# A change to a kernel

A Trainium2 kernel in Tile for eight cores. Each change is traced through the code before it is run; then its result is given, and at the end why.

## The inputs

From the reference program:

~~~python
D_MODEL = 1024
BATCH = 1
SEQ = 256
DEPTH = 2
GRID_W = 64
CTX_LEN = 256
N_MOD = 9
D_FF = 2816
N_BRANCH = 4
BRANCH_WIDTH = D_MODEL // 2
GLA_HEADS = 4
GLA_DV = BRANCH_WIDTH // GLA_HEADS
GLA_DK = GLA_DV // 2
GLA_RANK = 16
GLA_NORMALIZER = 16.0
GLA_CHUNK = 64
SGU_GROUPS = 4
SGU_GC = BRANCH_WIDTH // SGU_GROUPS
SGU_CHUNK = 128
FNET_GROUPS = 4
FNET_GC = BRANCH_WIDTH // FNET_GROUPS
CONV_TAPS = 3
EPS = 1e-6
IN_SIZES = (GLA_HEADS * GLA_DK, GLA_HEADS * GLA_DK, BRANCH_WIDTH, BRANCH_WIDTH, 2 * GLA_RANK,
            BRANCH_WIDTH, BRANCH_WIDTH, BRANCH_WIDTH, BRANCH_WIDTH, BRANCH_WIDTH, BRANCH_WIDTH)
COL_Q = GLA_HEADS * GLA_DK
COL_K = 2 * GLA_HEADS * GLA_DK
COL_V = COL_K + BRANCH_WIDTH
COL_R = COL_V + BRANCH_WIDTH
COL_A = COL_R + 2 * GLA_RANK
IN_WIDTH = COL_A + 6 * BRANCH_WIDTH
kernel_name = 'hybrid_gla_sgu_fnet_conv_dit_block'
_drawn_inputs = setup_float32
def setup_float32(seed: int = 0) -> dict:
    key = jax.random.key(0)
    ks = jax.random.split(key, 22)
    def nrm(k, shape, scale):
        return scale * jax.random.normal(k, shape, jnp.float32)
    return {
        'x': nrm(ks[0], (BATCH, SEQ, D_MODEL), 1.0),
        'c': nrm(ks[1], (BATCH, D_MODEL), 1.0),
        'ctx': nrm(ks[2], (BATCH, CTX_LEN, D_MODEL), 1.0),
        'c_ctx': nrm(ks[3], (D_MODEL,), 1.0),
        'w_ada': nrm(ks[4], (DEPTH, D_MODEL, N_MOD * D_MODEL), 0.5 * D_MODEL ** -0.5),
        'b_ada': nrm(ks[5], (DEPTH, N_MOD * D_MODEL), 0.02),
        'g_norm': 1.0 + nrm(ks[6], (DEPTH, 3, D_MODEL), 0.05),
        'w_ff1': nrm(ks[7], (DEPTH, 2, D_MODEL, D_FF), D_MODEL ** -0.5),
        'w_ff3': nrm(ks[8], (DEPTH, 2, D_MODEL, D_FF), D_MODEL ** -0.5),
        'w_ff2': nrm(ks[9], (DEPTH, 2, D_FF, D_MODEL), D_FF ** -0.5),
        'w_in': nrm(ks[10], (DEPTH, D_MODEL, IN_WIDTH), D_MODEL ** -0.5),
        'w_gla_a2': nrm(ks[11], (DEPTH, 2, GLA_RANK, GLA_HEADS * GLA_DK), GLA_RANK ** -0.5),
        'b_gla_a2': 2.0 + nrm(ks[12], (DEPTH, 2, GLA_HEADS * GLA_DK), 0.1),
        'g_gla_norm': 1.0 + nrm(ks[13], (DEPTH, GLA_HEADS, GLA_DV), 0.05),
        'w_sgu': nrm(ks[14], (DEPTH, SGU_GROUPS, SGU_CHUNK, SGU_CHUNK), 0.5 * SGU_CHUNK ** -0.5),
        'b_sgu': 1.0 + nrm(ks[15], (DEPTH, SGU_GROUPS, SGU_CHUNK), 0.1),
        'w_conv': nrm(ks[16], (DEPTH, CONV_TAPS, BRANCH_WIDTH), CONV_TAPS ** -0.5),
        'w_branch': nrm(ks[17], (DEPTH, N_BRANCH, BRANCH_WIDTH, D_MODEL), BRANCH_WIDTH ** -0.5),
        'w_gate': nrm(ks[18], (DEPTH, N_BRANCH, D_MODEL, D_MODEL), D_MODEL ** -0.5),
        'b_gate': nrm(ks[19], (DEPTH, N_BRANCH, D_MODEL), 0.02),
        'w_out': nrm(ks[20], (DEPTH, D_MODEL, D_MODEL), D_MODEL ** -0.5),
        'g_final': 1.0 + nrm(ks[21], (D_MODEL,), 0.05),
    }
def setup_float32(seed=0):
    import zlib
    import numpy as np
    out = dict(_drawn_inputs(seed))
    spreads = {}
    factors = {'b_gla_a2': 53.184, 'g_gla_norm': 7.203, 'b_gate': 8.0, 'w_gla_a2': 8.0, 'b_sgu': 2.702}
    for name, (base, spread) in spreads.items():
        noise = np.random.default_rng([zlib.crc32(name.encode()), seed]).standard_normal(out[name].shape)
        drawn = base * np.exp(spread * noise) if base else spread * noise
        out[name] = jnp.asarray(drawn.astype(out[name].dtype))
    for name, factor in factors.items():
        out[name] = (out[name] * factor).astype(out[name].dtype)
    return out
def setup_inputs():
    return {k: jnp.asarray(v).astype(jnp.bfloat16) for k, v in setup_float32(0).items()}
~~~

## The kernel

This version passes the check below. Parts that the changes do not touch are left out, as marked.

~~~python
import numpy as np
import ml_dtypes
import concourse.bass as bass
from concourse import mybir
BF = mybir.dt.bfloat16
F32 = mybir.dt.float32
ACT = mybir.ActivationFunctionType
ALU = mybir.AluOpType
GROUPS = [list(range(8))]
EPS = 1e-6
LEVELS = (64, 32, 16, 8, 4, 2, 1)
def input_shard_spec():
    eight = ("core_a", "core_b", "hbm")
    return {
        "x": (None, eight, None),
        "ctx": (None, eight, None),
        "w_ff1": (None, None, None, eight),
        "w_ff3": (None, None, None, eight),
        "w_ff2": (None, None, eight, None),
    }
def _constants():
    P = 128
    t = np.arange(P)
    S, T = t[:, None], t[None, :]
# ... lines 25 to 50 left out
        mb=np.concatenate(mb, axis=1),
        masks=np.concatenate(masks, axis=1),
    )
    offs, cols, o = {}, [], 0
    for k, v in parts.items():
        v = np.asarray(v, np.float32)
        offs[k] = (o, o + v.shape[1])
        o += v.shape[1]
        cols.append(v)
    table = np.concatenate(cols, axis=1).astype(ml_dtypes.bfloat16)
    cl = []
    for half in range(2):
        own = half * 128 + t
        other = (1 - half) * 128 + t
        sc = 1.0 / np.sqrt(256.0 * 128.0)
        blocks = []
        for f, sg in ((np.cos, 1.0), (np.sin, -1.0)):
            for src in (own, other):
                blocks.append(sg * sc * f(2 * np.pi * np.outer(src, own) / 256))
        cl.append(np.concatenate(blocks, axis=1))
    cl = np.stack(cl).astype(ml_dtypes.bfloat16)
    vec = np.zeros((2, P, 6), np.float32)
    fwd = (t < 64).astype(np.float32)
    for half in range(2):
        w = np.where(fwd > 0, half, 1 - half)
        vec[half, :, 0] = w
        vec[half, :, 1] = 1 - w
        vec[half, :, 2] = half
        vec[half, :, 3] = 1 - half
        vec[half, :, 4] = 1 - fwd
        vec[half, :, 5] = fwd
    return offs, table, cl, vec
class Plan:
    def __init__(self):
        self.clk = dict(pe=0.0, act=0.0, dve=0.0, pool=0.0)
        self.fin, self.acc, self.tags = {}, {}, {}
        self.coll = {}
        self.loads = []
        self.last = 0.0
    def alloc(self, t, tag, bufs):
        ring = self.tags.setdefault(tag, [])
        n = t.tensor.name
        self.fin[n] = self.acc[n] = 0.0
        if len(ring) >= bufs:
            old = min(ring, key=lambda o: self.acc[o])
            ring.remove(old)
            self.fin[n] = self.acc[n] = self.acc[old] + 0.15
        ring.append(n)
    def when(self, *aps):
        return max([self.fin.get(a.tensor.name, 0.0) for a in aps], default=0.0)
    def op(self, e, cost, outs, ins):
        t = max(self.clk[e], self.when(*outs) - 0.05 if e != "pe" else 0.0, self.when(*ins))
        for o in outs:
            t = max(t, self.fin.get(o.tensor.name, 0.0) if o.tensor.name not in self.wrote else 0.0)
        end = t + cost
        self.clk[e] = end
        vis = end + (0.2 if e == "pe" else 0.14)
        for o in outs:
            self.wrote.add(o.tensor.name)
            self.fin[o.tensor.name] = max(self.fin.get(o.tensor.name, 0.0), vis)
        for a in (*outs, *ins):
            self.acc[a.tensor.name] = max(self.acc.get(a.tensor.name, 0.0), vis)
        self.last = max(self.last, vis)
    wrote = set()
    def exchange(self, dst, src, stream, nbytes):
        t = max(self.when(src) + 0.45, self.coll.get(stream, 0.0) + 0.8)
        end = t + nbytes / 360e3 + 1.0
        self.coll[stream] = end
        self.acc[src.tensor.name] = max(self.acc.get(src.tensor.name, 0.0), end - 0.5)
        self.fin[dst.tensor.name] = self.acc[dst.tensor.name] = end
        self.last = max(self.last, end)
    def load(self, dst, nbytes, depth):
        t = max(self.loads[-1] if self.loads else 0.0, self.loads[-depth] + 2.0 if len(self.loads) >= depth else 0.0)
        end = max(t, self.when(dst) - 2.0) + nbytes / 330e3
        self.loads.append(end)
        self.fin[dst.tensor.name] = end + 2.2
class Modelled:
    def __init__(self, eng, name, plan):
        self.eng, self.name, self.plan = eng, name, plan
    def __getattr__(self, f):
        fn = getattr(self.eng, f)
        def call(*a, **k):
            aps = [v for v in (*a, *k.values()) if hasattr(v, "tensor")]
            outs = [aps[0]] + ([k["accum_out"]] if "accum_out" in k else [])
            ins = [v for v in aps if not any(v is o for o in outs)]
            n = aps[0].free_size()
            if self.name == "pe":
                cost = max(0.027, n * 0.00047 * (4 if aps[1].dtype == F32 else 1))
            elif self.name == "act":
                cost = 0.05 + n * 0.00096
            else:
                cost = 0.065 + n * 0.00104
            self.plan.op(self.name, cost, outs, ins)
            return fn(*a, **k)
        return call
class Tiles:
    def __init__(self, pool, plan, bufs):
        self.pool, self.plan, self.bufs = pool, plan, bufs
    def tile(self, shape, dtype, **k):
        t = self.pool.tile(shape, dtype, **k)
        self.plan.alloc(t, (id(self), k.get("tag") or k["name"]), k.get("bufs") or self.bufs)
        return t
def kernel(tc, ins, outs):
    nc = tc.nc
    plan = Plan()
    V0, A0, SP, PO = nc.vector, nc.scalar, nc.sync, nc.gpsimd
    V, A, PE = Modelled(V0, "dve", plan), Modelled(A0, "act", plan), Modelled(nc.tensor, "pe", plan)
    offs, table, cl_np, vec_np = _constants()
    tab_d = nc.inline_tensor(table, name="k_tab")
    cl_d = nc.inline_tensor(cl_np, name="k_cl")
    vec_d = nc.inline_tensor(vec_np, name="k_vec")
    from contextlib import ExitStack
    es = ExitStack()
    with es:
        cpool = Tiles(es.enter_context(tc.sbuf_pool(name="const", bufs=1)), plan, 1)
        wpool = Tiles(es.enter_context(tc.sbuf_pool(name="wts", bufs=1)), plan, 1)
        apool = Tiles(es.enter_context(tc.sbuf_pool(name="acts", bufs=1)), plan, 1)
        xpool = Tiles(es.enter_context(tc.sbuf_pool(name="xch", bufs=1)), plan, 1)
        ppool = Tiles(es.enter_context(tc.psum_pool(name="ps", bufs=8)), plan, 8)
        es.enter_context(tc.manual_schedule(engines={mybir.EngineType.PE}))
        def ps(shape, dt=F32):
            return ppool.tile(shape, dt, name="ps", tag="ps")
        def allgather(dst, src, stream):
            with tc.collective(replica_groups=GROUPS, shared_outs=[dst], sems=1, stream=stream) as cc:
                (recv,) = cc.sems
                inc = cc.remote_dma_broadcast_einops(dst, src, remote_sem=recv, repeat="R p f -> S p R f")
                cc.wait_inc(recv, inc, acquire=[dst])
            plan.exchange(dst, src, stream, dst.partition_size() * dst.free_size() * (4 if dst.dtype == F32 else 2))
        def alltoall(dst, src, stream):
            with tc.collective(replica_groups=GROUPS, shared_outs=[dst], sems=1, stream=stream) as cc:
                (recv,) = cc.sems
                inc = cc.remote_dma_broadcast_einops(dst, src, remote_sem=recv, rearrange="R p S f -> S p R f")
                cc.wait_inc(recv, inc, acquire=[dst])
            plan.exchange(dst, src, stream, dst.partition_size() * dst.free_size() * (4 if dst.dtype == F32 else 2))
        A0.preload_act_table_set("natural_log_exp_and_others")
        pid = SP.partition_id()
        grp = pid // 2
        half = pid % 2
        bp = pid // 4
        cq = pid % 4
        vpid = V0.partition_id()
        vhalf = vpid % 2
        flow = []
        IN_FLIGHT = 3
        def wload(out, in_, n, free=False):
            kk = out.shape[1]
            step = (kk + n - 1) // n
            for i in range(0, kk, step):
                j = min(kk, i + step)
                ins_ = SP.dma_start(out=out[:, i:j], in_=in_[:, i:j])
                if not free and len(flow) >= IN_FLIGHT:
                    tc.add_manual_dep(
                        ins_.ins, flow[-IN_FLIGHT].ins.name,
                        mybir.DependencyInfo(mybir.DependencyClass.Sync, mybir.DependencyReason.DATA),
                        reason="dma pacing",
                    )
                flow.append(ins_)
                p = out[:, i:j]
                plan.load(out, p.partition_size() * p.free_size() * 2, 99 if free else IN_FLIGHT)
        tab = cpool.tile([128, table.shape[1]], BF, name="tab")
        early = offs["cs"][0]
        def C(k):
            a, b = offs[k]
            return tab[:, a:b]
        crow = cpool.tile([16, 128], BF, name="crow")
        A0.dma_start(out=crow[0:8, :], in_=ins["c"][0, :].rearrange("(k p) -> k p", p=128))
        SP.dma_start(out=crow[8:16, :], in_=ins["c_ctx"].rearrange("(k p) -> k p", p=128))
        A0.dma_start(out=tab[:, :early], in_=tab_d[:, :early])
        xrow = []
        for s, nm in enumerate(("x", "ctx")):
            t = xpool.tile([32, 1024], BF, name="xrow", tag=f"snd{s}")
            A0.dma_start(out=t[:], in_=ins[nm][0])
            xrow.append(t)
        wada = {}
        def load_ada(l, part, n, free=False):
            w = (384, 768)[part]
            t = wada[l, part] = wpool.tile([128, 8, w], BF, name=f"wada{l}{part}", tag=f"wada{part}")
            off = pid * w + (0, 3072)[part]
            wload(t[:], ins["w_ada"][l, :, bass.ds(off, w)].rearrange("(k p) c -> p k c", p=128), n, free)
        load_ada(0, 0, 2, True)
        vra = cpool.tile([128, 128], BF, name="vra")
        A0.dma_start(out=vra[0:72, :], in_=ins["b_ada"][0].rearrange("(r p) -> r p", p=128))
        A0.dma_start(out=vra[72:120, :], in_=ins["g_norm"].rearrange("l n (k p) -> (l n k) p", p=128))
        vrb = cpool.tile([128, 128], BF, name="vrb")
        A0.dma_start(out=vrb[0:72, :], in_=ins["b_ada"][1].rearrange("(r p) -> r p", p=128))
        A0.dma_start(out=vrb[72:80, :], in_=ins["g_final"].rearrange("(k p) -> k p", p=128))
        ffw = {}
        def load_ffn(l, j, free=False):
            a = wpool.tile([128, 8, 352], BF, name="w1", tag="w1", bufs=2)
            b = wpool.tile([128, 8, 352], BF, name="w3", tag="w3", bufs=2)
            c = wpool.tile([128, 3, 1024], BF, name="w2", tag="w2", bufs=2)
            wload(a[:], ins["w_ff1"][l, j].rearrange("(k p) c -> p k c", p=128), 2, free)
            wload(b[:], ins["w_ff3"][l, j].rearrange("(k p) c -> p k c", p=128), 2, free)
            wload(c[:, 0:2, :], ins["w_ff2"][l, j, 0:256, :].rearrange("(k p) c -> p k c", p=128), 2)
            wload(c[0:96, 2:3, :], ins["w_ff2"][l, j, 256:352, :].rearrange("(k p) c -> p k c", p=96), 1)
            ffw[l, j] = (a, b, c)
        load_ffn(0, 0, True)
        vec = cpool.tile([128, 6], F32, name="vec")
        SP.dma_start(out=vec[:], in_=vec_d[bass.ds(half, 1)].rearrange("o p c -> (o p) c"))
        for l in range(2):
            for b in range(2):
                SP.dma_start(
                    out=vrb[80 + 4 * l + 2 * b : 82 + 4 * l + 2 * b, :],
                    in_=ins["b_gate"][l, bass.ds(bp * 2 + b, 1), bass.ds(cq * 256, 256)].rearrange("o (c p) -> (o c) p", p=128),
                )
            SP.dma_start(
                out=vrb[88 + 3 * l : 91 + 3 * l, :], in_=ins["w_conv"][l, :, bass.ds(grp * 128, 128)]
            )
            SP.dma_start(
                out=vrb[94 + l : 95 + l, :], in_=ins["g_gla_norm"][l, bass.ds(grp, 1), :]
            )
        load_ada(0, 1, 4)
        mxw, hold = {}, {}
        def load_mixer(l):
            d = {}
            win = ins["w_in"][l].rearrange("(k p) c -> p k c", p=128)
            d["wty"] = wpool.tile([128, 8, 512], BF, name="wty", tag="wty")
            off = pid * 512 + 512 + ((pid + 6) // 8) * 32
            wload(d["wty"][:], win[:, :, bass.ds(off, 512)], 4)
            d["wqk"] = wpool.tile([128, 8, 128], BF, name="wqk", tag="wqk")
            d["wa"] = wpool.tile([128, 8, 32], BF, name="wa", tag="wa")
            wload(d["wqk"][:, :, 0:64], win[:, :, bass.ds(grp * 64, 64)], 1)
            wload(d["wqk"][:, :, 64:128], win[:, :, bass.ds(grp * 64 + 256, 64)], 1)
            wload(d["wa"][:], win[:, :, 1536:1568], 1)
            if l == 1:
                d["wv"] = wpool.tile([128, 8, 128], BF, name="wv", tag="wv")
                wload(d["wv"][:], win[:, :, bass.ds(grp * 128 + 512, 128)], 1)
            else:
                wload(tab[:, early:].unsqueeze(1)[:, :, 0:1408], tab_d[:, early:early + 1408].rearrange("p (o c) -> p o c", o=1), 1)
                wload(tab[:, early:].unsqueeze(1)[:, :, 1408:2816], tab_d[:, early + 1408:early + 2816].rearrange("p (o c) -> p o c", o=1), 1)
                wload(tab[:, early:].unsqueeze(1)[:, :, 2816:], tab_d[:, early + 2816:].rearrange("p (o c) -> p o c", o=1), 1)
                cl = hold["cl"] = cpool.tile([128, 4, 128], BF, name="cl")
                SP.dma_start(out=cl[:], in_=cl_d[bass.ds(half, 1)].rearrange("o p (b c) -> (o p) b c", b=4))
            d["wa2"] = cpool.tile([128, 128], BF, name=f"wa2_{l}")
            PO.memset(d["wa2"][:], 0.0)
            d["ba2"] = cpool.tile([1, 2, 64], BF, name=f"ba2_{l}")
            for r in range(8):
                o = 32 * (r // 2) + 16 * (r % 2)
                SP.dma_start(
# ... lines 290 to 293 left out
            d["ws"] = cpool.tile([128, 128], BF, name=f"ws_{l}")
            SP.dma_start(out=d["ws"][:], in_=ins["w_sgu"][l, bass.ds(grp, 1)].rearrange("o i j -> (o i) j"))
            d["bs"] = cpool.tile([1, 128], BF, name=f"bs_{l}")
            SP.dma_start(out=d["bs"][:], in_=ins["b_sgu"][l, bass.ds(grp, 1), :])
            d["wg"] = wpool.tile([128, 2, 8, 256], BF, name="wg", tag="wg")
            d["wbr"] = wpool.tile([128, 2, 4, 256], BF, name="wbr", tag="wbr")
# ... lines 300 to 309 left out
            d["wo"] = wpool.tile([128, 2, 1024], BF, name="wo", tag="wo")
            wload(d["wo"][:], ins["w_out"][l, bass.ds(cq * 256, 256), :].rearrange("(k p) c -> p k c", p=128), 2)
            mxw[l] = d
        epsc = cpool.tile([128, 1], F32, name="epsc")
        V.memset(epsc[:], EPS)
        def sig_into(o, x, scale=-1.0, bias=0.0):
            A.activation(o, x, ACT.Exp, scale=scale, bias=bias)
            A.activation(o, o, ACT.Ln, bias=1.0)
            A.activation(o, o, ACT.Exp, scale=-1.0)
        def rsqrt(y, x):
            A.activation(y, x, ACT.Ln, bias=epsc[:])
            A.activation(y, y, ACT.Exp, scale=-0.5)
        pt = ps([128, 16], BF)
        PE.transpose(pt[:], crow[:], C("ident")[0:16, 0:16])
        csg = cpool.tile([128, 16], F32, name="csg")
        sig_into(csg[:], pt[:])
        csp = cpool.tile([128, 8, 2], BF, name="csp")
        V.tensor_tensor(
            csp[:].rearrange("p k s -> p s k"),
            csg[:].rearrange("p (s k) -> p s k", s=2), pt[:].rearrange("p (s k) -> p s k", s=2), ALU.mult,
        )
        sT = []
        for s in range(2):
            pt = ps([128, 8, 32], BF)
            for k in range(8):
                PE.transpose(pt[:, k, :], xrow[s][:, k * 128 : (k + 1) * 128], C("ident")[0:32, 0:32])
            t = cpool.tile([128, 8, 32], F32, name=f"sT{s}")
            V.tensor_copy(t[:], pt[:])
            sT.append(t)
        def vec_t(src, rows, nm):
            p = ps([128, 128], BF)
            PE.transpose(p[:, 0:rows], src[0:rows, :], C("ident")[0:rows, 0:rows])
            t = cpool.tile([128, rows], F32, name=nm)
            V.tensor_copy(t[:], p[:, 0:rows])
            return t
        mod, hT, mods = {}, {}, {}
        def adaln_mm(l, part, ntile):
            w = wada[l, part]
            pt = ps([128, ntile, 2])
            for t in range(ntile):
                for k in range(8):
                    PE.matmul(
                        pt[:, t, :], w[:, k, t * 128 : (t + 1) * 128], csp[:, k, :], start=(k == 0), stop=(k == 7)
                    )
            snd = cpool.tile([128, ntile * 2], F32, name=f"msnd{l}{part}")
            V.tensor_copy(snd[:], pt[:].rearrange("p t s -> p (t s)"))
            rcv = cpool.tile([128, 8, ntile * 2], F32, name=f"mrcv{l}{part}")
            allgather(rcv[:], snd[:], "m")
            return rcv
        def adaln_out(l, part, ntile, rcv, bias):
            m = cpool.tile([128, 8 * ntile, 2], F32, name=f"mod{l}{part}")
            V.tensor_tensor(
                m[:], rcv[:].rearrange("p r (t s) -> p (r t) s", s=2),
                bias.unsqueeze(2).to_broadcast([128, 8 * ntile, 2]), ALU.add,
            )
            mods[l, part] = m
        def mod_scale(l, n, sc):
            a = cpool.tile([128, 8, 2], F32, name=f"A{l}{n}")
            V.scalar_tensor_tensor(
                a[:], sc, 1.0, hold["gnorm"][:, l, n, :].unsqueeze(2).to_broadcast([128, 8, 2]), ALU.add, ALU.mult
            )
            return a
        def mod_first(l):
            m = mods[l, 0]
            g0 = cpool.tile([128, 8, 2], F32, name=f"G{l}0")
            mod[l, 0] = [mod_scale(l, 0, m[:, 8:16, :]), m[:, 0:8, :], g0]
            return g0, m
        def mod_gate(l):
            V.tensor_scalar(mod[l, 0][2][:], mods[l, 0][:, 16:24, :], 0.5, None, ALU.mult)
        def mod_rest(l):
            m = mods[l, 1]
            mod[l, 1] = [mod_scale(l, 1, m[:, 8:16, :]), m[:, 0:8, :], m[:, 16:24, :]]
            g2 = cpool.tile([128, 8, 2], F32, name=f"G{l}2")
            V.tensor_scalar(g2[:], m[:, 40:48, :], 0.5, None, ALU.mult)
            mod[l, 2] = [mod_scale(l, 2, m[:, 32:40, :]), m[:, 24:32, :], g2]
        def bcast(v, s):
            return v[:, :, s : s + 1].to_broadcast([128, 8, 32])
        tasks, events = [], {}
        def spawn(prio, gen, at=0.0):
            tasks.append([prio, len(tasks), gen, at, None])
        def run():
            while tasks:
                now = plan.clk["pe"]
                def ready(t):
                    if isinstance(t[4], str):
                        return max(t[3], events[t[4]]) if t[4] in events else None
                    return t[3]
                cand = [(ready(t), t) for t in tasks]
                cand = [(r, t) for r, t in cand if r is not None]
                assert cand, [t[4] for t in tasks]
                now = max(now, min(r for r, _ in cand))
                t = min((t for r, t in cand if r <= now + SLACK), key=lambda t: (t[0], t[1]))
                t[4] = None
                try:
                    y = next(t[2])
                except StopIteration:
                    tasks.remove(t)
                    continue
                t[3] = 0.0
                if isinstance(y, str):
                    t[4] = y
                elif isinstance(y, int):
                    t[0] = y
                elif y is not None:
                    t[3] = plan.when(*(y if isinstance(y, tuple) else (y,)))
        SLACK = 0.15
        def signal(ev, *aps):
            events[ev] = plan.when(*aps)
        def finish(gen):
            try:
                while True:
                    next(gen)
            except StopIteration as e:
                return e.value
        def rms(s):
            sq = apool.tile([128, 8, 32], BF, name="sq", tag=f"sq{s}")
            A.activation(sq[:], sT[s][:], ACT.Square)
            yield sq
            pm = ps([128, 32])
            for k in range(8):
                PE.matmul(pm[:], C("onesd"), sq[:, k, :], start=(k == 0), stop=(k == 7))
            rstd = apool.tile([128, 32], F32, name="rstd", tag=f"rstd{s}")
            rsqrt(rstd[:], pm[:])
            return rstd[:].unsqueeze(1).to_broadcast([128, 8, 32])
        def t_norm(s, l, n, rstd=None):
            sc, sh = mod[l, n][0], mod[l, n][1]
            xa = apool.tile([128, 8, 32], F32, name="xa", tag=f"xa{s}")
            if rstd is None:
                rstd = yield from rms(s)
            V.tensor_tensor(xa[:], sT[s][:], bcast(sc[:], s), ALU.mult)
            x2 = apool.tile([128, 8, 32], F32, name="x2", tag=f"x2{s}")
            V.tensor_tensor(x2[:], xa[:], rstd, ALU.mult)
            h = apool.tile([128, 8, 32], BF, name="hs", tag=f"hs{s}")
            V.tensor_tensor(h[:], x2[:], bcast(sh, s), ALU.add)
            t = xpool.tile([128, 8, 8, 32], BF, name="hT", tag=f"hT{s}")
            allgather(t[:].rearrange("p r k t -> p r (k t)"), h[:].rearrange("p k t -> p (k t)"), s)
            hT[s] = t
            yield t
        def proj(out, w, s):
            o = out.rearrange("p (r t) -> p r t", t=32)
            for k in range(8):
                PE.matmul(o, w(k), hT[s][:, :, k, :], start=(k == 0), stop=(k == 7))
        def t_tail(s, G, nk, lhs, mov, done=None):
            snd = xpool.tile([128, 8, 8, 32], BF, name="ysnd", tag=f"snd{s}")
            for b in range(4):
                p = ps([128, 2, 256])
                for d in range(2):
                    dt = 2 * b + d
                    for k in range(nk):
                        PE.matmul(p[:, d, :], lhs(k, dt), mov(k), start=(k == 0), stop=(k == nk - 1))
                for d in range(2):
                    dt = 2 * b + d
                    o = snd[:, :, dt, :]
                    i = p[:, d, :].rearrange("p (s t) -> p s t", t=32)
                    g = G[:, dt, s : s + 1]
                    if d == 0:
                        V.tensor_scalar(o, i, g, None, ALU.mult)
                    else:
                        A.activation(o, i, ACT.Copy, scale=g)
                if b < 3:
                    yield
            if done:
                signal(done)
            rcv = xpool.tile([128, 8, 8, 32], BF, name="yrcv", tag=f"rcv{s}", bufs=2)
            alltoall(rcv[:].rearrange("p r d t -> p r (d t)"), snd[:].rearrange("p r d t -> p r (d t)"), s)
            yield rcv
            p = ps([128, 8, 32])
            for r in range(8):
                PE.matmul(p[:], C("ident"), rcv[:, r], start=(r == 0), stop=(r == 7))
            V.tensor_tensor(sT[s][:], sT[s][:], p[:], ALU.add)
            yield sT[s]
        def t_ffn(s, l, j, n, done=None):
            w1, w3, w2 = ffw[l, j]
            yield w1, w3, hT[s]
            gT = apool.tile([128, 3, 256], BF, name="gT", tag=f"gT{s}")
            sp = ((0, 128), (128, 128), (256, 96))
            sas = {}
            for w, m in ((0, 0), (0, 1), (1, 0), (0, 2), (1, 1), (1, 2)):
                m0, mw = sp[m]
                p = ps([128, 256])
                proj(p[0:mw], lambda k: (w1, w3)[w][:, k, m0 : m0 + mw], s)
                if w == 0:
                    sa = sas[m] = apool.tile([128, 256], F32, name="sa", tag=f"sa{s}", bufs=2)
                    sig_into(sa[0:mw], p[0:mw])
                    V.tensor_tensor(sa[0:mw], sa[0:mw], p[0:mw], ALU.mult)
                else:
                    V.tensor_tensor(gT[0:mw, m, :], sas[m][0:mw], p[0:mw], ALU.mult)
                yield (gT, w2) if (w, m) == (1, 2) else None
            kw = (128, 128, 96)
            yield from t_tail(
                s, mod[l, n][2], 3,
                lambda k, dt: w2[0 : kw[k], k, dt * 128 : (dt + 1) * 128],
                lambda k: gT[0 : kw[k], k, :], done,
            )
        def transp(dst, src, rows=128):
            PE.transpose(dst, src, C("ident")[0:rows, 0:rows])
        def t_gla_prep(s, l, natural, g):
            d = mxw[l]
            yield d["wa"], d["wqk"]
            pa = ps([128, 256])
            o = pa[:].rearrange("p (r t) -> p r t", t=32)
            for k in range(8):
                q = k % 4
                PE.matmul(
                    o[32 * q : 32 * q + 32], d["wa"][:, k, :], hT[s][:, :, k, :],
                    start=(k < 4), stop=(k >= 4), skip_group_check=True,
                )
            order = token_order(natural)
            aT = apool.tile([128, 2, 128], BF, name="aT", tag=f"aT{s}")
            for o in range(2):
                V.tensor_copy(aT[:, o, :], pa[:, order[o]])
            yield
            pqk = ps([128, 256])
            proj(pqk[:], lambda k: d["wqk"][:, k, :], s)
            kT = apool.tile([128, 2, 128], BF, name="kT", tag=f"kT{s}")
            qT = apool.tile([128, 128], BF, name="qT", tag=f"qT{s}")
            for o in range(2):
                V.tensor_copy(kT[0:64, o, :], pqk[64:128, order[o]])
            if not natural:
                V.tensor_copy(kT[64:128, 0, :], pqk[64:128, order[0]])
                V.tensor_scalar(qT[0:64, :], pqk[0:64, order[0]], 0.125, None, ALU.mult)
                V.tensor_scalar(qT[64:128, :], pqk[0:64, order[0]], 0.125, None, ALU.mult)
            yield aT
            pl = ps([128, 2, 128])
            for o in range(2):
                PE.matmul(pl[:, o, :], aT[:, o, :], d["wa2"][:], start=True, stop=False)
                PE.matmul(
                    pl[:, o, :], C("ones")[0:1, :], d["ba2"][:].rearrange("o r c -> o (r c)"), start=False, stop=True
                )
            ab = apool.tile([128, 256], F32, name="ab", tag=f"ab{s}")
            plf = pl[:].rearrange("p o c -> p (o c)")
            A.activation(ab[:], plf, ACT.Abs)
            A.activation(ab[:], ab[:], ACT.Exp, scale=-1.0)
            A.activation(ab[:], ab[:], ACT.Ln, bias=1.0)
            gg = apool.tile([128, 256], F32, name="gg", tag=f"gg{s}")
            gh = apool.tile([128, 2, 2, 64], BF, name="gh", tag=f"gh{s}")
            gl = apool.tile([128, 2, 2, 64], BF, name="gl", tag=f"gl{s}")
            ghf = gh[:].rearrange("p o r c -> p (o r c)")
            V.scalar_tensor_tensor(ghf, plf, 0.0, ab[:], ALU.min, ALU.subtract)
            V.scalar_tensor_tensor(gg[:], plf, 0.0, ab[:], ALU.min, ALU.subtract)
            V.tensor_tensor(gl[:].rearrange("p o r c -> p (o r c)"), gg[:], ghf, ALU.subtract)
            pkt = ps([128, 2, 64], BF)
            for o in range(2):
                transp(pkt[:, o, :], kT[0:64, o, :], 64)
            kt = apool.tile([128, 2, 64], BF, name="kt", tag=f"kt{s}")
            V.tensor_copy(kt[:], pkt[:])
            yield gl, gh, kt
            pk = ps([128, 2, 2, 64])
            for r, mk in enumerate(("mkf", "mkb")):
                PE.matmul(pk[:, :, r, :], C(mk), gh[:, :, r, :], start=True, stop=False)
                PE.matmul(pk[:, :, r, :], C(mk), gl[:, :, r, :], start=False, stop=True)
            pt = ps([128, 2])
            for o in range(2):
                PE.matmul(pt[:, o : o + 1], gh[:, o].rearrange("p r c -> p (r c)"), C("ones")[:, 0:1], start=True, stop=False)
                PE.matmul(pt[:, o : o + 1], gl[:, o].rearrange("p r c -> p (r c)"), C("ones")[:, 0:1], start=False, stop=True)
            ek = apool.tile([128, 2, 2, 64], BF, name="ek", tag=f"ek{s}")
            A.activation(ek[:], pk[:], ACT.Exp, scale=1.0 / 16)
            tot = apool.tile([128, 2], F32, name="tot", tag=f"tot{s}")
            V.tensor_copy(tot[:], pt[:])
            kh = apool.tile([128, 2, 2, 64], BF, name="kh", tag=f"kh{s}")
# ... lines 570 to 573 left out
        def t_gla_levels(s, g):
            E = apool.tile([128, 8, 128], BF, name="E", tag=f"E{s}")
# ... lines 576 to 588 left out
            Q = apool.tile([128, 8, 128], BF, name="Q", tag=f"Q{s}")
            K = apool.tile([128, 7, 128], BF, name="K", tag=f"K{s}")
# ... lines 591 to 594 left out
        def local_v(s, l, order):
# ... lines 596 to 598 left out
            vf = apool.tile([128, 2, 128], BF, name="vf", tag="vf")
# ... lines 600 to 605 left out
            vt = apool.tile([128, 2, 128], BF, name="vt", tag=f"vt{s}")
# ... lines 607 to 609 left out
        def token_order(natural):
            if natural:
                return [slice(0, 128), slice(128, 256)]
            return [bass.ds(vhalf * 128, 128), bass.ds((1 - vhalf) * 128, 128)]
        def final_state(l, kv_own, kv_oth, tot, ci):
            tt = apool.tile([128, 2], F32, name="tt", tag="tt")
            V.tensor_tensor(tt[:, 0:1], tot[:, 1:2], vec[:, ci + 1 : ci + 2], ALU.mult)
            V.tensor_tensor(tt[:, 1:2], tot[:, 0:1], vec[:, ci : ci + 1], ALU.mult)
            te = apool.tile([128, 2], F32, name="te", tag="te")
            A.activation(te[:], tt[:], ACT.Exp, scale=1.0 / 16)
            s1 = apool.tile([128, 128], F32, name="s1", tag="s1")
            V.tensor_scalar(s1[:], kv_own, te[:, 0:1], None, ALU.mult)
            s0 = cpool.tile([128, 128], F32, name=f"s0_{l}")
            V.scalar_tensor_tensor(s0[:], kv_oth, te[:, 1:2], s1[:], ALU.mult, ALU.add)
            hold["s0", l] = s0
            signal(f"state{l}", s0)
        def t_ctx_state(l):
            g = {}
            vt = yield from local_v(1, l, token_order(True))
            yield from t_gla_prep(1, l, True, g)
            pkv = ps([128, 2, 128])
            for o in range(2):
                PE.matmul(pkv[:, o, :], g["kh"][:, o].rearrange("p r c -> p (r c)"), vt[:, o, :], start=True, stop=True)
            final_state(l, pkv[:, 0, :], pkv[:, 1, :], g["tot"], 4)
            yield
        def t_front(s, l, x):
            d = mxw[l]
            yield d["wty"], hT[s]
            snd = xpool.tile([128, 4, 2, 256], BF, name="psnd", tag=f"snd{s}")
# ... lines 639 to 646 left out
            rcv = xpool.tile([128, 8, 2, 128], BF, name="prcv", tag=f"rcv{s}", bufs=2)
# ... lines 648 to 653 left out
        def t_gates(s, l, x):
            d = mxw[l]
            th = apool.tile([128, 2, 2, 256], BF, name="th", tag=f"th{s}")
            x["th"] = th
            yield d["wg"], hT[s]
            for b in range(2):
                for ct in range(2):
# ... lines 661 to 663 left out
                    e = apool.tile([128, 256], F32, name="ge", tag="ge", bufs=2)
# ... lines 665 to 669 left out
        def t_gla(s, l, x):
# ... lines 671 to 674 left out
            Si = apool.tile([128, 128], BF, name="Si", tag=f"Si{s}")
            yield from t_gla_levels(s, g)
            Q, K = g["Q"], g["K"]
            MA = apool.tile([128, 15, 128], BF, name="MA", tag=f"MA{s}")
# ... lines 679 to 696 left out
            if s == 1:
# ... lines 698 to 700 left out
                vt = apool.tile([128, 2, 128], BF, name="vt", tag="vt1")
# ... lines 702 to 708 left out
            else:
                pv = ps([128, 128], BF)
                transp(pv[:], rcv[:, 0, 1, :])
                vo = apool.tile([128, 128], BF, name="vo", tag="vo")
# ... lines 713 to 715 left out
                vt = apool.tile([128, 1, 128], BF, name="vt", tag="vt0")
# ... lines 717 to 720 left out
                kvo = apool.tile([128, 128], F32, name="kvo", tag="kvo")
                V.tensor_copy(kvo[:], pkv[:])
                te = apool.tile([128, 1], F32, name="tex", tag="tex")
                A.activation(te[:], tot[:, 1:2], ACT.Exp, scale=1.0 / 16)
            rt = apool.tile([128, 128], F32, name="rt", tag=f"rt{s}")
            sig_into(rt[:], rcv[:, 1, 0, :])
            sr = apool.tile([128, 128], F32, name="sr", tag=f"sr{s}")
            V.tensor_tensor(sr[:], rt[:], rcv[:, 1, 0, :], ALU.mult)
            yield
            if s == 0:
                yield f"state{l}"
                s0 = hold["s0", l]
                t1 = apool.tile([128, 128], F32, name="sm1", tag="sm1")
# ... lines 734 to 741 left out
            ss = apool.tile([128, 1], F32, name="oss", tag=f"oss{s}")
            sq = apool.tile([128, 128], F32, name="osq", tag=f"osq{s}")
            A.activation(sq[:], po[:], ACT.Square, scale=128.0 ** -0.5, accum_out=ss[:])
            rs = apool.tile([128, 1], F32, name="ors", tag=f"ors{s}")
            rsqrt(rs[:], ss[:])
            on = apool.tile([128, 128], BF, name="on", tag=f"on{s}")
# ... lines 748 to 755 left out
        def t_rest(s, l, x):
# ... lines 757 to 762 left out
            zr = apool.tile([128, 128], F32, name="zr", tag=f"zr{s}")
            A.copy(zr[:], pz[:])
            st = apool.tile([128, 6], F32, name="bst", tag=f"bst{s}")
            V.bn_stats(st[:], zr[:])
            ag = apool.tile([128, 2], F32, name="bag", tag=f"bag{s}")
            V.bn_aggr(ag[:], st[:])
            rv = apool.tile([128, 1], F32, name="brv", tag=f"brv{s}")
            rsqrt(rv[:], ag[:, 1:2])
            z = apool.tile([128, 128], BF, name="z", tag=f"z{s}")
# ... lines 772 to 775 left out
            xc = apool.tile([128, 2, 256], BF, name="xc", tag=f"xc{s}")
            A.copy(xc[:], px[:])
            cw = hold["wconv"]
            if s == 0:
                zp = apool.tile([128, 2, 66], BF, name="zp0", tag=f"zp0{s}")
# ... lines 781 to 785 left out
            else:
                zp = apool.tile([128, 1, 130], BF, name="zp1", tag=f"zp1{s}")
# ... lines 788 to 797 left out
            y = apool.tile(shp, F32, name="cy", tag=f"cy{s}")
# ... lines 799 to 821 left out
        def t_back(s, l, x, done):
# ... lines 823 to 825 left out
            yield x["ev"] + "o"
            snd = xpool.tile([128, 2, 4, 256], BF, name="bsnd", tag=f"snd{s}")
            for b in (1, 0):
                V.tensor_copy(
                    snd[:, b], br[:, 2 * b : 2 * b + 2, :].rearrange("p b t -> p (b t)").unsqueeze(1).to_broadcast([128, 4, 256])
                )
            rcv = xpool.tile([128, 8, 2, 128], BF, name="brcv", tag=f"rcv{s}", bufs=2)
            alltoall(
                rcv[:].rearrange("p r b t -> p r (b t)"), snd[:].rearrange("p b q t -> p (b q) t"), s
            )
            yield rcv
            yield x["ev"] + "g"
            th = x["th"]
            m = apool.tile([128, 2, 256], BF, name="m", tag=f"m{s}")
            for ct in range(2):
                tm = []
                for b in range(2):
                    p = ps([128, 2, 128])
                    for g in range(4):
                        PE.matmul(
                            p[:], d["wbr"][:, b, g, ct * 128 : (ct + 1) * 128], rcv[:, 2 * g : 2 * g + 2, b, :],
                            start=(g == 0), stop=(g == 3),
                        )
                    t = apool.tile([128, 256], F32, name="tm", tag=f"tm{b}")
                    V.tensor_tensor(t[:], th[:, b, ct, :], p[:].rearrange("p h t -> p (h t)"), ALU.mult)
                    tm.append(t)
                V.tensor_tensor(m[:, ct, :], tm[0][:], tm[1][:], ALU.add)
                yield m if ct else None
            yield from t_tail(
                s, mod[l, 1][2], 2,
                lambda k, dt: d["wo"][:, k, dt * 128 : (dt + 1) * 128],
                lambda k: m[:, k, :], done,
            )
        def t_mixer(s, l, pr, done):
            x = dict(ev=f"m{s}{l}", br=apool.tile([128, 4, 128], BF, name="br", tag=f"br{s}"))
            spawn(pr[0], t_gla(s, l, x))
            spawn(pr[2], t_rest(s, l, x))
            spawn(pr[1], t_gates(s, l, x))
            yield from t_front(s, l, x)
            yield pr[2]
            yield from t_back(s, l, x, done)
        def mixer_consts(l):
            d = mxw[l]
            p = ps([128, 128], BF)
            transp(p[:], d["ws"][:])
            d["wsT"] = cpool.tile([128, 128], BF, name=f"wsT{l}")
            V.tensor_copy(d["wsT"][:], p[:])
        def setup_b():
            vtb = vec_t(vrb, 96, "vtb")
            hold["vtb"] = vtb
            hold["gfin"] = vtb[:, 72:80]
            bg = cpool.tile([128, 8], F32, name="bg")
            V.tensor_scalar(bg[:], vtb[:, 80:88], -1.0, None, ALU.mult)
            hold["bg"] = bg
            hold["wconv"] = vtb[:, 88:94]
            hold["ggla"] = vtb[:, 94:96]
        rstd0 = [finish(rms(0)), finish(rms(1))]
        rcv0 = adaln_mm(0, 0, 3)
        vta = vec_t(vra, 120, "vta")
        hold["gnorm"] = vta[:, 72:120].rearrange("p (l n k) -> p l n k", l=2, n=3)
        load_mixer(0)
        def t_ada0():
            yield wada[0, 1]
            r = adaln_mm(0, 1, 6)
            setup_b()
            yield r
            adaln_out(0, 1, 6, r, vta[:, 24:72])
            mod_rest(0)
            signal("ada0")
        def t_ada1():
            vtb = hold["vtb"]
            r = adaln_mm(1, 0, 3)
            yield r
            adaln_out(1, 0, 3, r, vtb[:, 0:24])
            mod_first(1)
            mod_gate(1)
            r = adaln_mm(1, 1, 6)
            yield r
            adaln_out(1, 1, 6, r, vtb[:, 24:72])
            mod_rest(1)
            signal("ada1")
        def t_load():
            load_ffn(0, 1)
            yield "ada0"
            load_ada(1, 0, 2)
            load_ada(1, 1, 4)
            yield "f00_0"
            yield "f00_1"
            load_ffn(1, 0)
            yield wada[1, 0], wada[1, 1]
            yield from t_ada1()
            yield "x00_0"
            yield "x00_1"
            load_mixer(1)
            signal("mx1")
            yield "f01_0"
            yield "f01_1"
            load_ffn(1, 1)
            signal("ff11")
        def t_x():
            yield from t_norm(0, 0, 0, rstd0[0])
            yield from t_ffn(0, 0, 0, 0, "f00_0")
            yield "ada0"
            yield from t_norm(0, 0, 1)
            yield from t_mixer(0, 0, (0, 1, 0), "x00_0")
            yield from t_norm(0, 0, 2)
            yield "ffw01"
            yield from t_ffn(0, 0, 1, 2, "f01_0")
            yield "ada1"
            yield from t_norm(0, 1, 0)
            yield from t_ffn(0, 1, 0, 0)
            yield from t_norm(0, 1, 1)
            yield "mx1"
            yield from t_mixer(0, 1, (0, 1, 0), "x10_0")
            yield from t_norm(0, 1, 2)
            yield "ff11"
            yield from t_ffn(0, 1, 1, 2)
        def t_c():
            yield from t_norm(1, 0, 0, rstd0[1])
            mod_gate(0)
            yield from t_ffn(1, 0, 0, 0, "f00_1")
            yield "ada0"
            yield from t_norm(1, 0, 1)
            yield from t_mixer(1, 0, (0, 3, 2), "x00_1")
            yield from t_norm(1, 0, 2)
            yield "ffw01"
            yield from t_ffn(1, 0, 1, 2, "f01_1")
            yield "ada1"
            yield from t_norm(1, 1, 0)
            yield from t_ffn(1, 1, 0, 0)
            yield from t_norm(1, 1, 1)
            yield "mx1"
            yield from t_ctx_state(1)
        adaln_out(0, 0, 3, rcv0, vta[:, 0:24])
        mod_first(0)
        signal("ffw01")
        spawn(0, t_x())
        spawn(0, t_c())
        spawn(1, t_ada0())
        spawn(4, t_load())
        run()
        rstd = finish(rms(0))
        xa = apool.tile([128, 8, 32], F32, name="xa", tag="xa0")
        V.tensor_tensor(xa[:], sT[0][:], hold["gfin"].unsqueeze(2).to_broadcast([128, 8, 32]), ALU.mult)
        xo = apool.tile([128, 8, 32], BF, name="xo", tag="xo")
        V.tensor_tensor(xo[:], xa[:], rstd, ALU.mult)
        pf = ps([32, 8, 128], BF)
        for k in range(8):
            transp(pf[:, k, :], xo[:, k, :])
        orow = xpool.tile([32, 1024], BF, name="orow", tag="hT1")
        V.tensor_copy(orow[:], pf[:].rearrange("p k d -> p (k d)"))
        oall = wpool.tile([32, 8, 1024], BF, name="oall", tag="wada1")
        allgather(oall[:], orow[:], 0)
        SP.dma_start(out=outs[0][0].rearrange("(r p) c -> p r c", p=32), in_=oall[:])
~~~

## The check

Each version is built for the chip and then run in the instruction-level simulator with its race detector on. The run must end, and the outputs must be finite and agree with the reference within bounds. A version can fail by a data race, a semaphore race, a deadlock, NaN or inf, wrong values, a read of memory that it has not written, or a refusal by the build. The simulator fills memory that was never written with NaN and refuses most reads of bytes that still belong to an earlier tile. Tile gives a tile its slot at its first write; tiles of one tag take their slots in the order in which the code first writes them, while other ready work may be reordered; a deadlock over slots is found when the kernel is built.

## Change 1, to the kernel above

~~~diff
--- before.py
+++ after.py
@@ -167,7 +167,7 @@
         apool = Tiles(es.enter_context(tc.sbuf_pool(name="acts", bufs=1)), plan, 1)
         xpool = Tiles(es.enter_context(tc.sbuf_pool(name="xch", bufs=1)), plan, 1)
         ppool = Tiles(es.enter_context(tc.psum_pool(name="ps", bufs=8)), plan, 8)
-        es.enter_context(tc.manual_schedule(engines={mybir.EngineType.PE}))
+        es.enter_context(tc.manual_schedule(engines={mybir.EngineType.PE, mybir.EngineType.Activation, mybir.EngineType.DVE}))
         def ps(shape, dt=F32):
             return ppool.tile(shape, dt, name="ps", tag="ps")
         def allgather(dst, src, stream):
@@ -444,6 +444,8 @@
             t = xpool.tile([128, 8, 8, 32], BF, name="hT", tag=f"hT{s}")
             allgather(t[:].rearrange("p r k t -> p r (k t)"), h[:].rearrange("p k t -> p (k t)"), s)
             hT[s] = t
+            if (l, n) == (0, 0) and s == 0:
+                mod_gate(0)
             yield t
         def proj(out, w, s):
             o = out.rearrange("p (r t) -> p r t", t=32)
@@ -942,11 +944,10 @@
             yield from t_ffn(0, 1, 1, 2)
         def t_c():
             yield from t_norm(1, 0, 0, rstd0[1])
-            mod_gate(0)
             yield from t_ffn(1, 0, 0, 0, "f00_1")
             yield "ada0"
             yield from t_norm(1, 0, 1)
-            yield from t_mixer(1, 0, (0, 3, 2), "x00_1")
+            yield from t_mixer(1, 0, (2, 3, 2), "x00_1")
             yield from t_norm(1, 0, 2)
             yield "ffw01"
             yield from t_ffn(1, 0, 1, 2, "f01_1")
@@ -960,7 +961,7 @@
         mod_first(0)
         signal("ffw01")
         spawn(0, t_x())
-        spawn(0, t_c())
+        spawn(2, t_c())
         spawn(1, t_ada0())
         spawn(4, t_load())
         run()
~~~

### Trace

1. The hunks in order.
 - `manual_schedule` gains `Activation` and `DVE` beside `PE`; no buffer changes.
 - `t_norm` calls `mod_gate(0)` after the allgather when `(l, n) == (0, 0)` and `s == 0`. It touches `G00` and `mods[0, 0][:, 16:24, :]`.
 - `t_c` loses its `mod_gate(0)`.
 - The ctx mixer of layer 0 has priorities `(2, 3, 2)` instead of `(0, 3, 2)`.
 - `t_c` is spawned at 2 instead of 0. Shapes, tags and bufs stay.

2. Who writes `G00` before its first read? `mod_first(0)` runs before the spawns, allocates `g0` and stores it in `mod[0, 0]`. At the first trip of `run`, all four tasks have ready time 0, so `min(... key=(t[0], t[1]))` takes `t_x`. `rstd0[0]` is given, so its `t_norm` reaches the new call without a yield. `V.tensor_scalar(mod[l, 0][2][:], mods[l, 0][:, 16:24, :], 0.5, ...)` is thus emitted in the first `next`. Both `t_tail` readers, `G[:, dt, s : s + 1]` for s = 0 and s = 1, come later. One write covers [128, 8, 2], both columns.

3. Does the moved call fire exactly once and legally? Layer 0, norm 0, stream 0 occurs once; layer 1 has its own `mod_gate(1)` in `t_ada1`. The operands are F32 SBUF on DVE as before. `mods[0, 0]` is written by `adaln_out(0, 0, 3, ...)` before `spawn`, so the DVE's code order holds producer before consumer.

4. Can fixed order on PE, ACT and DVE make a wait cycle? Every data dependence points from an earlier emitted instruction to a later one, since the Python code reads a tile after emitting its writer. A cycle then needs a tile whose first write is emitted before the last access of the tile whose slot it needs. The early ACT-queue loads (`crow`, `tab`, `xrow`, `vra`, `vrb`) target fresh tiles and wait on no computation. Question left for each ring below.

5. PSUM: eight slots, one bank each. `t_ffn` emits `sig_into` and the multiply before its yield; `t_tail` emits both evacuations of `p` before yielding; `t_gla_prep` copies `pa`, `pqk`, `pl`, `pkt`, `pk` and `pt` in the same stretch where those lines are printed. So a new task interleaving leaves few printed PSUM tiles open at a switch. The middle of `t_gla` is left out, so its held tiles cannot be counted.

6. Stream tags `snd{s}` and `rcv{s}` (bufs 2). In layer 0 the order for s = 1, up to the mixer's tail, is ffn `yrcv`, `prcv`, `brcv`, tail `yrcv`. The tail's tile follows `yield x["ev"] + "o"`, and `m` is computed from `brcv` earlier. This order is set by yields, not priorities. `tm{b}` is shared by streams, but both tiles are written and summed into `m` with no yield between.

7. `hT{s}` is rebound by the next norm; could a slow ctx `t_gates` at 3 read the new one? `t_back` does `yield x["ev"] + "g"` before its tail, and the next `t_norm` follows the tail.

8. Could the lower ctx priority starve an event? `t_gla` for s = 0 does `yield f"state{l}"`; a task waiting on an unsignalled event returns None from `ready` and leaves the candidates. Ctx `t_gla` at 2 then runs and produces the state. It needs nothing from x: its gates are `ada0` and its own exchange.

9. `"ffw01"` is signalled before `load_ffn(0, 1)` is called in `t_load`, at priority 4. Is `ffw[0, 1]` set in time? After `t_x`, `t_ada0` and `t_c` take their first steps, x and ctx wait for `hT`, priced at least 1.0 µs after the send, and `t_ada0` waits for `wada[0, 1]`, queued after the first FFN weights. `t_load` has ready time 0, so it runs in that gap, long before `ffw[0, 1]` is read.

10. Weight slots: `load_ffn(1, 0)` follows `f00_0` and `f00_1`; `load_mixer(1)` follows `x00_0` and `x00_1`; the `wada` reuse follows `ada0`. These events are signalled after the last readers are emitted, whatever the priorities.

11. Does fixed order drop any synchronisation? Queue order is not data visibility: the Trainium skill's VectorE page says its DRAIN does not make a same-engine read-after-write safe. The diff removes no dependence, and Tile still derives the waits from the accesses; the hunk fixes issue order only.

12. No fault was found. The riskiest new access is the ctx tail's read of `G00` now that its own task no longer writes it. The priority 0 of `t_x` and the yield-free path to `mod_gate(0)` close it. Residual doubt is a slot deadlock in the left-out parts of `t_gla`. The forecast is a pass.

Verdict before the run: it passes the check (chance of passing: 82 in 100).

### Result

The version passed the check.

## Why change 1 passed

A near version read memory that it had not written, or went out of bounds:

~~~text
concourse.bass_interp.WorkerFailure: Worker process crashed during simulation: 1 (exit code 1), 2 (exit code 1), 3 (exit code 1), 4 (exit code 1), 5 (exit code 1), 6 (exit code 1), 7 (exit code 1), 8 (exit code 1)
Worker 1 raised RuntimeError: Attempt to read data for sbuf tensor G00_300 (id: 42) accessed memory that's uninitialized
(The other workers' errors are in this exception's `raised`, and on stderr.)
~~~

From that version to this one:

~~~diff
--- before.py
+++ after.py
@@ -445,4 +445,6 @@
             allgather(t[:].rearrange("p r k t -> p r (k t)"), h[:].rearrange("p k t -> p (k t)"), s)
             hT[s] = t
+            if (l, n) == (0, 0) and s == 0:
+                mod_gate(0)
             yield t
         def proj(out, w, s):
@@ -943,5 +945,4 @@
         def t_c():
             yield from t_norm(1, 0, 0, rstd0[1])
-            mod_gate(0)
             yield from t_ffn(1, 0, 0, 0, "f00_1")
             yield "ada0"
~~~

The weak place is `G00`. `mod_first(0)` only allocates it; `mod_gate(0)` makes its sole write, and both streams' `t_tail` read it through `G[:, dt, s : s + 1]`. The writer must be emitted before the first reader, and task priorities decide that order.

In the near version the write stood in `t_c`, after the `yield t` that ends `t_norm`, with `spawn(2, t_c())` as here. The message reports `G00_300` read uninitialized. In code order `t_c` gates before its own FFN, so the early reader must be stream 0's `t_tail`; the message names no instruction.

Likely mechanism: when `t_x` waits on `gT`, `t_ada0` at priority 1 precedes `t_c` at 2, so `t_x` resumes before the gate is emitted. In the kernel before the change `t_c` had priority 0 and took such a gap ahead of `t_ada0`. The modelled times are not printed.

Here the gate is in `t_x`'s first step. All four tasks start at time 0, `t_x` holds the smallest key (0, 0), and `rstd0[0]` is supplied, so no yield lies before `mod_gate(0)`. `mods[0, 0]` is filled before the spawns. The rule, reader emitted after writer, comes from the code and the message.

On a chip. No chip run of this version is shown, and a pass in the simulator leaves that open.

The trace in hindsight. The forecast was right. Step 2 decided it: write first, readers later, both columns covered by one [128, 8, 2] write.

Step 8 is false in "It needs nothing from x": the ctx mixer follows ctx's first FFN, whose tail reads `G00`, now written in `t_x`'s first step. Its gates are also more than `ada0` and its own exchange: `t_front` waits for `wty`, and `t_gla_prep` for `wa` and `wqk`. In step 6 "(bufs 2)" holds for `rcv{s}` only; `snd{s}` has one slot. Step 12 holds for this version, where ctx's tail reads a tile that another task writes. In the near version ctx gated before its own tail, so stream 0's tail was the exposed reader; the same line closes both.

Steps 5, 6, 7, 8 and 10 lean partly on left-out lines of the mixer tasks. The pass settles the open slot-deadlock doubt for this build and simulation only.

To carry over. When priorities of cooperating generators change, find each tile written in one task and read in another, and check that the write is emitted before the first reader without relying on which task fills a gap.
